# Mixer section: PSUM bank rotation for the gate_b/branch_b granules and re-ordering of the interleaved attention/gate step schedule

A Trainium2 kernel in raw Bass, reviewed for correctness before it was run.

## The reference

~~~python
import jax, jax.numpy as jnp
from jax import lax
import numpy as np
D_MODEL = 1024
BATCH = 1
SEQ = 512
DEPTH = 1
N_HEADS = 8
N_KV = 2
GQ = N_HEADS // N_KV
HD = 64
Q_WIDTH = N_HEADS * HD
KV_WIDTH = N_KV * HD
WINDOW = 128
BLK = 128
N_FGROUPS = 4
FG_DIM = 128
F_WIDTH = N_FGROUPS * FG_DIM
N_BUCKETS = 32
MAX_DIST = 128
D_FF = 2816
EPS = 1e-6
NEG = -1e30
IN_WIDTH = Q_WIDTH + 2 * KV_WIDTH + F_WIDTH + 2 * D_MODEL
kernel_name = "hybrid_window_gqa_fnet_gated_macaron"
def _rms(x, g):
    xf = x.astype(jnp.float32)
    y = xf * lax.rsqrt(jnp.mean(xf * xf, axis=-1, keepdims=True) + EPS)
    return (y * g.astype(jnp.float32)).astype(x.dtype)
def _swiglu(h, w_up, w_down):
    gate, up = jnp.split(h @ w_up, 2, axis=-1)
    return (jax.nn.silu(gate) * up) @ w_down
def _t5_bucket_and_rel():
    rel = (np.arange(3 * BLK)[None, :] - BLK) - np.arange(BLK)[:, None]
    half = N_BUCKETS // 2
    max_exact = half // 2
    ret = (rel > 0).astype(np.int32) * half
    n = np.abs(rel)
    n_safe = np.maximum(n, 1).astype(np.float32)
    large = max_exact + (np.log(n_safe / max_exact) / np.log(MAX_DIST / max_exact)
                         * (half - max_exact)).astype(np.int32)
    large = np.minimum(large, half - 1)
    bucket = ret + np.where(n < max_exact, n, large)
    return rel, bucket.astype(np.int32)
def _window_attention(q, k, v, sink, rel_bias):
    B, S = q.shape[0], q.shape[1]
    nb = S // BLK
    qb = q.reshape(B, nb, BLK, N_KV, GQ, HD).astype(jnp.float32)
    pad = ((0, 0), (BLK, BLK), (0, 0))
    kp = jnp.pad(k, pad).reshape(B, nb + 2, BLK, N_KV, HD)
    vp = jnp.pad(v, pad).reshape(B, nb + 2, BLK, N_KV, HD)
    def win(t):
        return jnp.concatenate([t[:, :-2], t[:, 1:-1], t[:, 2:]], axis=2).astype(jnp.float32)
    kw, vw = win(kp), win(vp)
    s = jnp.einsum('bnqkgd,bnjkd->bnkgqj', qb, kw) * (HD ** -0.5)
    rel, bucket = _t5_bucket_and_rel()
    bias = rel_bias.astype(jnp.float32)[bucket]
    bias = jnp.transpose(bias, (2, 0, 1)).reshape(N_KV, GQ, BLK, 3 * BLK)
    key_idx = np.arange(nb)[:, None] * BLK - BLK + np.arange(3 * BLK)[None, :]
    mask = (np.abs(rel) <= WINDOW)[None] & ((key_idx >= 0) & (key_idx < S))[:, None, :]
    mask = jnp.asarray(mask)[None, :, None, None]
    s = jnp.where(mask, s + bias, NEG)
    sk = sink.astype(jnp.float32).reshape(1, 1, N_KV, GQ, 1, 1)
    m = jnp.maximum(s.max(axis=-1, keepdims=True), sk)
    p = jnp.exp(s - m)
    w = p / (p.sum(axis=-1, keepdims=True) + jnp.exp(sk - m))
    o = jnp.einsum('bnkgqj,bnjkd->bnqkgd', w, vw)
    return o.reshape(B, S, Q_WIDTH).astype(q.dtype)
def _fourier_mix(f):
    B, S = f.shape[0], f.shape[1]
    fg = f.astype(jnp.float32).reshape(B, S, N_FGROUPS, FG_DIM)
    y = jnp.fft.fft2(fg, axes=(1, 3), norm="ortho").real
    return y.reshape(B, S, F_WIDTH).astype(f.dtype)
def setup_inputs(seed: int = 0) -> dict:
    key = jax.random.key(seed)
    ks = jax.random.split(key, 20)
    f32 = jnp.float32
    def w(k, shape, fan_in):
        return jax.random.normal(k, shape, f32) * (fan_in ** -0.5)
    def gain(k, shape):
        return 1.0 + 0.02 * jax.random.normal(k, shape, f32)
    return {
        "x": jax.random.normal(ks[0], (BATCH, SEQ, D_MODEL), f32),
        "g_ffn1": gain(ks[1], (DEPTH, D_MODEL)),
        "w_up1": w(ks[2], (DEPTH, D_MODEL, 2 * D_FF), D_MODEL),
        "w_down1": w(ks[3], (DEPTH, D_FF, D_MODEL), D_FF),
        "g_mix": gain(ks[4], (DEPTH, D_MODEL)),
        "w_in": w(ks[5], (DEPTH, D_MODEL, IN_WIDTH), D_MODEL),
        "b_gate": 0.01 * jax.random.normal(ks[6], (DEPTH, 2 * D_MODEL), f32),
        "sink": 0.5 * jax.random.normal(ks[7], (DEPTH, N_HEADS), f32),
        "rel_bias": 0.5 * jax.random.normal(ks[8], (N_BUCKETS, N_HEADS), f32),
        "w_branch_a": w(ks[9], (DEPTH, Q_WIDTH, D_MODEL), Q_WIDTH),
        "w_branch_b": w(ks[10], (DEPTH, F_WIDTH, D_MODEL), F_WIDTH),
        "w_out": w(ks[11], (DEPTH, D_MODEL, D_MODEL), D_MODEL),
        "g_ffn2": gain(ks[12], (DEPTH, D_MODEL)),
        "w_up2": w(ks[13], (DEPTH, D_MODEL, 2 * D_FF), D_MODEL),
        "w_down2": w(ks[14], (DEPTH, D_FF, D_MODEL), D_FF),
        "g_final": gain(ks[15], (D_MODEL,)),
    }
def reference(x, g_ffn1, w_up1, w_down1, g_mix, w_in, b_gate, sink, rel_bias,
              w_branch_a, w_branch_b, w_out, g_ffn2, w_up2, w_down2, g_final):
    o_q = Q_WIDTH
    o_k = o_q + KV_WIDTH
    o_v = o_k + KV_WIDTH
    o_f = o_v + F_WIDTH
    for l in range(DEPTH):
        x = x + 0.5 * _swiglu(_rms(x, g_ffn1[l]), w_up1[l], w_down1[l])
        h = _rms(x, g_mix[l])
        z = h @ w_in[l]
        q, k, v = z[..., :o_q], z[..., o_q:o_k], z[..., o_k:o_v]
        f = z[..., o_v:o_f]
        gates = jax.nn.sigmoid(z[..., o_f:] + b_gate[l])
        gate_a, gate_b = gates[..., :D_MODEL], gates[..., D_MODEL:]
        y_a = _window_attention(q, k, v, sink[l], rel_bias) @ w_branch_a[l]
        y_b = _fourier_mix(f) @ w_branch_b[l]
        x = x + (gate_a * y_a + gate_b * y_b) @ w_out[l]
        x = x + 0.5 * _swiglu(_rms(x, g_ffn2[l]), w_up2[l], w_down2[l])
    return _rms(x, g_final)
_drawn_inputs = setup_inputs
def setup_inputs(seed=0):
    import zlib
    import numpy as np
    out = dict(_drawn_inputs(seed))
    spreads = {}
    factors = {'g_ffn1': 6.11,
     'g_mix': 7.208,
     'b_gate': 64.0,
     'sink': 8.0,
     'g_ffn2': 7.717,
     'g_final': 8.168}
    for name, (base, spread) in spreads.items():
        noise = np.random.default_rng([zlib.crc32(name.encode()), seed]).standard_normal(out[name].shape)
        drawn = base * np.exp(spread * noise) if base else spread * noise
        out[name] = __import__('jax').numpy.asarray(drawn.astype(out[name].dtype))
    for name, factor in factors.items():
        out[name] = (out[name] * factor).astype(out[name].dtype)
    return out
~~~

## The kernel before

This version passed the check below.

Parts that the change does not touch are left out, as marked.

~~~python
from contextlib import ExitStack
import numpy as np
import concourse.bass as bass
from concourse import mybir
F32 = mybir.dt.float32
F32R = mybir.dt.float32r
ACT = mybir.ActivationFunctionType
ALU = mybir.AluOpType
P = 128
SEQ, D_MODEL, D_FF = 512, 1024, 2816
N_HEADS, N_KV, HD = 8, 2, 64
GQ = N_HEADS // N_KV
BLK = WINDOW = 128
N_BUCKETS, MAX_DIST = 32, 128
N_FGROUPS, FG_DIM = 4, 128
Q_WIDTH, KV_WIDTH, F_WIDTH = N_HEADS * HD, N_KV * HD, N_FGROUPS * FG_DIM
EPS, NEG = 1e-6, -1e30
DK = D_MODEL // P
FK = D_FF // P
TB = SEQ // P
SLOTS = 4
BANKS = 4
DOWN_TILES = [list(range(14, 20)), list(range(2, 8)), list(range(8, 14)), [20, 21, 0, 1]]
DOWN_PARTS = [len(tiles) for tiles in DOWN_TILES]
assert sorted(sum(DOWN_TILES, [])) == list(range(FK)) and len(DOWN_PARTS) == SLOTS
DIRECT = 6
PAIRS = FK - DIRECT
assert DIRECT % 2 == 0 and PAIRS % 2 == 0
UP_GRANULES = 2 * DIRECT + SLOTS * PAIRS
G_UP = [0, None]
G_DOWN = [UP_GRANULES, None]
G_F = G_DOWN[0] + SLOTS * DK
G_K = G_F + N_FGROUPS
G_V, G_Q = G_K + 1, G_K + 2
G_B = G_Q + GQ
G_A = G_B + 2 * DK
G_OUT = G_A + 2 * DK
G_UP[1] = G_OUT + DK
G_DOWN[1] = G_UP[1] + UP_GRANULES
G_WIN = [g + 2 * DIRECT for g in G_UP]
G_END = G_DOWN[1] + SLOTS * DK
O_UP = [0, None]
O_DOWN = [2 * DIRECT, None]
O_F = O_DOWN[0] + DK
O_K = O_F + N_FGROUPS
O_V, O_Q = O_K + 1, O_K + 2
O_B = O_Q + GQ
O_A = O_B + 2 * DK
O_OUT = O_A + 2 * DK
O_UP[1] = O_OUT + DK
O_DOWN[1] = O_UP[1] + 2 * DIRECT
NORM_FFN1, NORM_MIX, NORM_FFN2, NORM_FINAL = range(4)
B_SUM, B_RSTD = 4, 5
B_CH, B_POS = 4, 6
B_S = 4
B_PT, B_O = [2, 6], 3
B_B = [1, 0, 7]
HALF = SEQ // 2
T_B11, T_2, T_B21, T_4, T_1, T_3, T_B22, T_B12 = range(8)
T_HI_ORDER = [T_B11, T_1, T_B21, T_2, T_4, T_3, T_B22]
T_LO_ORDER = [T_B11, T_2, T_B21, T_4, T_1, T_3, T_B22]
HK = DK // 2
G0, G1, G2, G3 = range(4)
W_X, W_Y = [4, 5], [6, 7]
CONV = [7, 8, 9, 1, 2, 3, 4, 5, 6, 0, 10]
NPOS = SEQ // 2 + 2
CH_AT = TB * 2 * NPOS
TABLE = CH_AT + 2 * FG_DIM
X_BANKS = 6
X_ORDER = [("h", 0), ("w", 0), ("h", 1), ("h", 2), ("x", 0), ("h", 3), ("h", 4), ("x", 1), ("h", 5),
           ("h", 6), ("s", 0), ("h", 7), ("x", 2), ("w", 1), ("x", 3), ("x", 4), ("s", 1), ("s", 2),
           ("s", 3), ("x", 5), ("x", 6), ("x", 7), ("w", 2), ("s", 4), ("s", 5), ("s", 6), ("s", 7),
           ("w", 3)]
NREL = 2 * WINDOW + 1
ROWS = 4 * DK + 2 * DK
def t5_buckets():
    rel = np.arange(-WINDOW, WINDOW + 1)
    half = N_BUCKETS // 2
    max_exact = half // 2
    n = np.abs(rel)
    n_safe = np.maximum(n, 1).astype(np.float32)
    large = max_exact + (np.log(n_safe / max_exact) / np.log(MAX_DIST / max_exact)
                         * (half - max_exact)).astype(np.int32)
    large = np.minimum(large, half - 1)
    return (rel > 0).astype(np.int32) * half + np.where(n < max_exact, n, large)
def shape_constants():
    s, k = np.arange(SEQ)[:, None], np.arange(NPOS)[None, :]
    turn = 2 * np.pi * ((s * k) % SEQ) / SEQ
    scale = 1.0 / np.sqrt(SEQ * FG_DIM)
    pos = np.concatenate([np.cos(turn) * scale, -np.sin(turn) * scale], axis=1)
    pos = pos.reshape(TB, P, 2 * NPOS).transpose(1, 0, 2).reshape(P, CH_AT)
    c = np.arange(FG_DIM)
    turn = 2 * np.pi * ((c[:, None] * c[None, :]) % FG_DIM) / FG_DIM
    tables = np.concatenate([pos, np.cos(turn), np.sin(turn)], axis=1).astype(np.float32)
    onehot = np.zeros((N_BUCKETS, NREL + 1), np.float32)
    onehot[t5_buckets(), NREL - 1 - np.arange(NREL)] = 1.0
    return {"tables": tables, "onehot": onehot}
def window(nb):
    blocks = [TB - 1 - j for j in (nb + 1, nb, nb - 1) if 0 <= j < TB]
    return blocks, blocks[0] - (TB - 2 - nb)
MIXER = """
    f 0; f 1; f 2; f 3; channels 0; k; v; positions 0; channels 1; q 0; positions 1; channels 2; q 1;
    positions 2; channels 3; q 2; turn_v; positions 3; q 3;
    scores 0 0; scores 0 1; gate_b 0 0 0; gate_b 0 0 1; scores 0 2; scores 0 3; max 0; gate_b 0 0 2; exp 0;
    scores 1 0; normalize 0; gate_b 0 0 3; gate_b 0 1 0; scores 1 1; turn 0 0; turn 0 1; scores 1 2;
    gate_b 0 1 1; values 0 0; scores 1 3; max 1; values 0 1; exp 1; normalize 1; gate_b 0 1 2; gate_b 0 1 3;
    branch_b 0 0 0; sigmoid 0;
    scores 2 0; scores 2 1; turn 1 0; branch_b 0 0 1; turn 1 1; branch_b 0 1 0; values 1 0; values 1 1;
    scores 2 2; scores 2 3; max 2; take_b 0 0; exp 2; normalize 2; branch_b 0 1 1; gate_b 1 0 0; gate_b 1 0 1;
    take_b 0 1; gate_b 1 0 2; gate_b 1 0 3; turn 2 0; turn 2 1;
    scores 3 0; scores 3 1; gate_b 1 1 0; values 2 0; turn 2 2; values 2 1; scores 3 2; scores 3 3; max 3;
    exp 3; normalize 3; gate_b 1 1 1; gate_b 1 1 2; gate_b 1 1 3; values 2 2; sigmoid 1;
    scores 4 0; branch_b 1 0 0; turn 3 0; turn 3 1; scores 4 1; branch_b 1 0 1; values 3 0; turn 3 2;
    values 3 1; scores 4 2; scores 4 3; max 4; exp 4; take_b 1 0; branch_b 1 1 0; normalize 4; values 3 2;
    branch_b 1 1 1; gate_b 2 0 0;
    scores 5 0; scores 5 1; take_b 1 1; gate_b 2 0 1; turn 4 0; turn 4 1; gate_b 2 0 2; gate_b 2 0 3;
    values 4 0; values 4 1; turn 4 2; scores 5 2; scores 5 3; max 5; exp 5; normalize 5; gate_b 2 1 0;
    values 4 2; gate_b 2 1 1; gate_b 2 1 2; gate_b 2 1 3; branch_b 2 0 0; turn 5 0; turn 5 1;
    scores 6 0; scores 6 1; values 5 0; turn 5 2; values 5 1; scores 6 2; scores 6 3; max 6; exp 6;
    branch_b 2 0 1; values 5 2; normalize 6; branch_b 2 1 0; branch_b 2 1 1; sigmoid 2; take_b 2 0; take_b 2 1;
    gate_b 3 0 0; gate_b 3 0 1; turn 6 0;
    scores 7 0; turn 6 1; gate_b 3 0 2; scores 7 1; values 6 0; scores 7 2; scores 7 3; values 6 1; max 7;
    exp 7; normalize 7; gate_b 3 0 3; gate_b 3 1 0; gate_b 3 1 1; gate_b 3 1 2; gate_b 3 1 3; turn 7 0;
    turn 7 1; branch_b 3 0 0; branch_b 3 0 1; values 7 0; branch_b 3 1 0; values 7 1; branch_b 3 1 1;
    sigmoid 3; take_b 3 0; take_b 3 1;
"""
def mixer_schedule():
    words = [step.split() for step in MIXER.replace("\n", " ").split(";") if step.strip()]
    return [(kind, *map(int, numbers)) for kind, *numbers in words]
def granule_tiles(g):
    for down in G_DOWN:
        if down <= g < down + SLOTS * DK:
            return DOWN_PARTS[(g - down) % SLOTS]
    if G_B <= g < G_A and (g - G_B) % SLOTS >= 2 or G_A <= g < G_OUT and (g - G_A) % 2:
        return GQ
    return DK
def landed(g):
    return 16 * (g // SLOTS + 1 - PAIRS * sum(g >= down for down in G_DOWN))
def window_count(q, group):
    if group == G3:
        return SLOTS * (q + 1) - (q == PAIRS - 1)
    if group == G0:
        return SLOTS * q - 1 if q else 0
    return SLOTS * q + group
def turn_index(u, b):
    return sum(len(window(v // N_KV)[0]) for v in range(u)) + b
def build(nc, io):
    x, out = io["x"], io["out"]
    w_up = [io["w_up1"][0].rearrange("(k p) n -> p k n", p=P), io["w_up2"][0].rearrange("(k p) n -> p k n", p=P)]
    w_down = [io["w_down1"][0].rearrange("(k p) n -> p k n", p=P), io["w_down2"][0].rearrange("(k p) n -> p k n", p=P)]
    w_in = io["w_in"][0].rearrange("(k p) n -> p k n", p=P)
    w_a = io["w_branch_a"][0]
    w_b = io["w_branch_b"][0].rearrange("(k p) n -> p k n", p=P)
    w_out = io["w_out"][0].rearrange("(k p) n -> p k n", p=P)
    bias_rows = nc.dram_tensor("bias_rows", [N_HEADS, SEQ], F32, kind="Internal").ap()
    steps = mixer_schedule()
    with ExitStack() as ctx:
        base = 16512
        at = [base]
        TILE_AT = SEQ * 4
        def place(name, shape, dt, offset=None):
            here = at[0] if offset is None else offset
            size = int(np.prod(shape[1:])) * 4
            t = nc.alloc_sbuf_tensor_at(name, shape, dt, offset=here)
            if offset is None:
                at[0] = here + (size + 31) // 32 * 32
            return t, here, (size + 31) // 32 * 32
        even_t, _, _ = place("even_t", [P, NPOS], F32)
        consts, _, _ = place("consts", [P, ROWS], F32)
        warm, _, _ = place("warm", [P, 2], F32)
        sink, _, _ = place("sink", [P, N_HEADS], F32)
        half, _, _ = place("half", [P, TB], F32)
        var, _, _ = place("var", [P, TB], F32)
        rinv, _, _ = place("rinv", [P, TB], F32)
        mx, _, _ = place("mx", [P, 2, GQ], F32)
        negm, _, _ = place("negm", [P, 2, GQ], F32)
        sdiff, _, _ = place("sdiff", [P, 2, GQ], F32)
        psumr, _, _ = place("psumr", [P, 2, GQ], F32)
        esink, _, _ = place("esink", [P, 2, GQ], F32)
        den, _, _ = place("den", [P, 2, GQ], F32)
        rden, _, _ = place("rden", [P, 2, GQ], F32)
        at[0] = (at[0] + TILE_AT - 1) // TILE_AT * TILE_AT
        xT, _, _ = place("xT", [P, DK * SEQ], F32)
        h_hi, h_at, _ = place("h_hi", [P, DK * SEQ], F32R)
        h_lo, _, _ = place("h_lo", [P, DK * SEQ], F32R)
        t_sum, _, _ = place("t_sum", [P, 8, HK, HALF], F32, h_at)
        t_lo, _, _ = place("t_lo", [P, 7, HK, HALF], F32R, h_at)
        raw, _, _ = place("raw", [P, SLOTS, DK, P], F32)
        w_hi, _, _ = place("w_hi", [P, SLOTS, DK, P], F32R)
        w_lo, _, _ = place("w_lo", [P, SLOTS, DK, P], F32R)
        rstd, _, _ = place("rstd", [P, SEQ], F32)
        ssum, ssum_at, _ = place("ssum", [P, SEQ], F32)
        sq, _, _ = place("sq", [P, 2, SEQ], F32)
        p1_t, _, p1_size = place("p1_t", [P, 2, HALF], F32, ssum_at)
        u2_t, _, u2_size = place("u2_t", [P, 2, HALF], F32, ssum_at + p1_size)
        u3_t, _, _ = place("u3_t", [P, HALF], F32, ssum_at + p1_size + u2_size)
        ga_t, _, _ = place("ga_t", [P, SEQ], F32)
        gb_t, _, _ = place("gb_t", [P, SEQ], F32)
        ua_t, ua_at, _ = place("ua_t", [P, SEQ], F32)
        ub_t, _, _ = place("ub_t", [P, SEQ], F32)
        bias_row, br_at, _ = place("bias_row", [N_HEADS, SEQ], F32)
        assert br_at + SEQ * 4 == ua_at + 3 * SEQ * 4
        gate_t, up_t = [ga_t, gb_t], [ua_t, ub_t]
        s_a, _, _ = place("s_a", [P, GQ, 3 * BLK], F32, ssum_at)
        s_b, _, _ = place("s_b", [P, GQ, 3 * BLK], F32, ua_at)
        s_t = [s_a, s_b]
        y_t, _, _ = place("y_t", [P, SEQ], F32)
        rows = y_t
        ident, _, _ = place("ident", [P, P], F32)
        ones, _, _ = place("ones", [P, P], F32)
        assert at[0] % (TILE_AT // 2) == 0
        a_hi, act_at, a_size = place("a_hi", [P, FK * SEQ], F32R)
        a_lo, al_at, _ = place("a_lo", [P, FK * SEQ], F32R)
        a_t, _, _ = place("a_t", [P, FK * SEQ], F32, al_at)
        hf_at = al_at + (FK - 2 * DK) * SEQ * 4
        assert FK - 2 * DK >= DIRECT
        hf_hi, _, _ = place("hf_hi", [P, DK * SEQ], F32R, hf_at)
        hf_lo, _, _ = place("hf_lo", [P, DK * SEQ], F32R, hf_at + DK * SEQ * 4)
        t_hi, _, t_size = place("t_hi", [P, 7, HK, HALF], F32R, act_at)
        raw_b, _, raw_size = place("raw_b", [P, SLOTS, DK, P], F32, act_at + t_size)
        assert t_size + raw_size <= a_size
        pair_raw = [raw_b, raw]
        assert at[0] <= nc.sbuf_usable_end, (at[0], nc.sbuf_usable_end)
        act_end = at[0]
        x_rows, _, xr_size = place("x_rows", [P, TB, D_MODEL], F32, act_at)
        gain_rows, gr_at, gr_size = place("gain_rows", [DK, P], F32, h_at)
        table_b, tb_at, tb_size = place("table_b", [N_BUCKETS, N_HEADS], F32, gr_at + gr_size)
        onehot, _, _ = place("onehot", [N_BUCKETS, NREL + 1], F32, tb_at + tb_size)
        here = [act_at]
        def reuse(name, shape, dt):
# ... lines 231 to 256 left out
        banks = [ctx.enter_context(nc.psum_tensor(f"bank{i}", [P, SEQ], F32)) for i in range(8)]
        def sem(name):
            return ctx.enter_context(nc.semaphore(name))
# ... lines 260 to 431 left out
        def _(act):
# ... lines 433 to 615 left out
            for r in range(2):
# ... lines 617 to 631 left out
                for step in steps:
# ... lines 633 to 654 left out
                    elif kind == "q":
# ... lines 656 to 660 left out
                        last.then_inc(proj_hi_ready, 1)
                    elif kind == "turn_v":
                        act.wait_ge(v_turned, 1)
                        copy(v_hi[:, :, :], banks[B_CH][:, :]).then_inc(v_hi_ready, 1)
                    elif kind == "channels":
                        grp = step[1]
                        for i in range(2):
                            act.wait_ge(ab_done, 2 * grp + i + 1)
                            copy(ab_hi[:, 2 * i:2 * i + 2, :], banks[B_CH + i][:, :]).then_inc(ab_hi_ready, 1)
                    elif kind == "positions":
                        grp = step[1]
                        act.wait_ge(even_done, grp + 1)
# ... lines 673 to 676 left out
                        copy(fy_hi[:, grp, :], y_t[:, :]).then_inc(y_hi_ready, 1)
                    elif kind == "exp":
                        u = step[1]
                        width = len(window(u // N_KV)[0]) * BLK
# ... lines 681 to 685 left out
                        nc.scalar.activation(esink[:, u % 2, :], sdiff[:, u % 2, :], ACT.Exp).then_inc(exp_ready, 1)
                    elif kind == "turn":
                        t = turn_index(*step[1:])
                        act.wait_ge(pt_done, t + 1)
                        if t >= 2:
                            act.wait_ge(pt_used, t - 1)
                        copy(pt_hi[:, t % 2, :], banks[B_PT[t % 2]][:, :]).then_inc(pt_hi_ready, 1)
                    elif kind == "values":
                        u, b = step[1:]
                        nb, kv = u // N_KV, u % N_KV
                        if b == len(window(nb)[0]) - 1:
                            rows_v = slice(kv * HD, (kv + 1) * HD)
                            act.wait_ge(pt_used, turn_index(u, b) + 1)
                            copy(qo_hi[rows_v, :, nb * BLK:(nb + 1) * BLK],
                                 banks[B_O][rows_v, :].rearrange("p (c q) -> p c q", c=GQ)
                                 ).then_inc(o_hi_ready, 1)
                    elif kind == "gate_b" and step[3] == 3:
                        split_hi(G_B + SLOTS * step[1] + step[2] + SLOTS)
                    elif kind == "sigmoid":
                        pair = step[1]
                        for i in range(2):
                            b = 5 * DK + 2 * pair + i
                            act.wait_ge(out_read, O_B + SLOTS * pair + i + 1)
                            nc.scalar.activation(gate_t[i][:, :], gate_t[i][:, :], ACT.Sigmoid,
                                                 bias=consts[:, b:b + 1]).then_inc(gate_ready, 1)
                    elif kind == "branch_b" and step[3] == 1:
                        split_hi(G_B + SLOTS * step[1] + 2 + step[2] + SLOTS)
                def mix(pair, n=SLOTS):
# ... lines 714 to 749 left out
        def _(dve):
# ... lines 751 to 976 left out
            for r in range(2):
# ... lines 978 to 988 left out
                for step in steps:
# ... lines 990 to 1016 left out
                    elif kind == "q":
# ... lines 1018 to 1026 left out
                        last.then_inc(proj_lo_ready, 1)
                    elif kind == "turn_v":
                        dve.wait_ge(v_hi_ready, 1)
                        lo(v_lo[:, :, :], banks[B_CH][:, :].rearrange("p (t d) -> p t d", t=TB),
                           v_hi[:, :, :]).then_inc(v_lo_ready, 1)
                    elif kind == "channels":
                        grp = step[1]
                        for i in range(2):
                            dve.wait_ge(ab_hi_ready, 2 * grp + i + 1)
                            lo(ab_lo[:, 2 * i:2 * i + 2, :],
                               banks[B_CH + i][:, :].rearrange("p (t d) -> p t d", t=2),
                               ab_hi[:, 2 * i:2 * i + 2, :]).then_inc(ab_lo_ready, 1)
                    elif kind == "positions":
                        grp, h = step[1], SEQ // 2
                        dve.wait_ge(odd_done, grp + 1)
# ... lines 1042 to 1047 left out
                        lo(fy_lo[:, grp, :], y_t[:, :], fy_hi[:, grp, :]).then_inc(y_lo_ready, 1)
                    elif kind == "scores":
                        u, c = step[1:]
                        nb, kv, b = u // N_KV, u % N_KV, u % 2
# ... lines 1052 to 1057 left out
                        vec.tensor_tensor_reduce(
                            out=s_t[b][:, c, 0:width], in0=banks[B_S + c % 2][:, 0:width],
                            in1=bias[:, GQ * kv + c, w0 * BLK:w0 * BLK + width], scale=1.0, scalar=NEG,
                            op0=ALU.add, op1=ALU.max, accum_out=mx[:, b, c:c + 1]).then_inc(s_read, 1)
                    elif kind == "max":
                        u = step[1]
                        b, kv = u % 2, u % N_KV
                        sk = sink[:, GQ * kv:GQ * (kv + 1)]
                        dve.wait_ge(s_read, GQ * (u + 1))
                        vec.tensor_tensor(mx[:, b, :], mx[:, b, :], sk, ALU.max).then_inc(max_ready, 1)
                        dve.wait_ge(max_ready, 3 * u + 1)
                        vec.tensor_scalar(negm[:, b, :], mx[:, b, :], -1.0, None, ALU.mult).then_inc(max_ready, 1)
                        vec.tensor_tensor(sdiff[:, b, :], sk, mx[:, b, :], ALU.subtract).then_inc(max_ready, 1)
                    elif kind == "normalize":
                        u = step[1]
                        b = u % 2
# ... lines 1074 to 1082 left out
                        last.then_inc(probs_ready, 1)
                    elif kind == "turn":
                        t = turn_index(*step[1:])
                        dve.wait_ge(pt_hi_ready, t + 1)
                        lo(pt_lo[:, t % 2, :], banks[B_PT[t % 2]][:, :], pt_hi[:, t % 2, :]).then_inc(pt_lo_ready, 1)
                    elif kind == "values":
                        u, b = step[1:]
                        nb, kv = u // N_KV, u % N_KV
                        if b == len(window(nb)[0]) - 1:
                            rows_v, cols = slice(kv * HD, (kv + 1) * HD), slice(nb * BLK, (nb + 1) * BLK)
                            dve.wait_ge(o_hi_ready, u + 1)
                            lo(qo_lo[rows_v, :, cols],
                               banks[B_O][rows_v, :].rearrange("p (c q) -> p c q", c=GQ),
                               qo_hi[rows_v, :, cols]).then_inc(o_lo_ready, 1)
                    elif kind == "gate_b" and step[3] == 3:
                        g, i = G_B + SLOTS * step[1] + step[2], step[2]
                        split_lo(g + SLOTS)
                        dve.wait_ge(w_used, g + 1)
                        bank = banks[B_B[(g - G_B) % 3]]
                        if step[1]:
                            dve.wait_ge(out_read, O_B + g - G_B - 1)
                        vec.tensor_tensor(gate_t[i][:, :], bank[:, :], rstd[:, :], ALU.mult).then_inc(out_read, 1)
                    elif kind == "branch_b" and step[3] == 1:
                        pair, i = step[1:3]
                        split_lo(G_B + SLOTS * pair + 2 + i + SLOTS)
                    elif kind == "take_b":
                        pair, i = step[1:]
                        dve.wait_ge(w_used, G_B + SLOTS * pair + 2 + i + 1)
                        dve.wait_ge(gate_ready, 2 * pair + i + 1)
                        bank = banks[B_B[(SLOTS * pair + 2 + i) % 3]]
                        vec.tensor_tensor(tile(mix_b, 2 * pair + i), bank[:, :], gate_t[i][:, :],
                                          ALU.mult).then_inc(out_read, 1)
# ... lines 1115 to 1195 left out
        def _(pe):
# ... lines 1197 to 1349 left out
            def ffn_down(r, it, first=False, last=False, n=2 * SLOTS):
                for c in range(2):
# ... lines 1352 to 1357 left out
                    for j in range(SLOTS):
                        g = G_DOWN[r] + SLOTS * c + j
                        if first and c == 0:
                            if j == 1:
                                last_product(r, PAIRS - 1)
                            need = len(CONV) * r + 1 + max(CONV.index(i // 2) for i in DOWN_TILES[j])
                            pe.wait_ge(a_hi_ready, need)
                            pe.wait_ge(a_lo_ready, need)
# ... lines 1366 to 1369 left out
            for r in range(2):
# ... lines 1371 to 1374 left out
                pair_frame(r, 1)
                with pe.Fori(0, PAIRS // 2 - 1) as it:
                    pair_frame(r, 2, it)
                    pair_frame(r, 3, it)
                ffn_down(r, 0, first=True)
                with pe.Fori(1, DK // 2 - r) as it:
                    ffn_down(r, it)
                if r == 1:
                    ffn_down(r, DK // 2 - 1, last=True)
                    break
                for step in steps:
                    kind = step[0]
                    if kind == "f":
                        grp = step[1]
                        o = O_F + grp
                        pe.wait_ge(out_read, o - 1 if grp < 2 else o - 3)
                        granule(G_F + grp, banks[o % BANKS][:, :], h_parts, by_tile=grp == 0,
                                x_ready_at=h_ready(NORM_MIX) if grp == 0 else None)
                        if grp == 0:
                            sum_squares(NORM_MIX)
                        if grp == 1:
                            spread_factors(NORM_MIX)
                    elif kind in ("k", "v", "q"):
                        i = {"k": 0, "v": 1, "q": 2}[kind] + (step[1] if kind == "q" else 0)
                        o = O_K + i
                        pe.wait_ge(out_read, o - 3)
                        granule(G_K + i, banks[o % BANKS][:, :], h_parts)
                    elif kind == "turn_v":
                        pe.wait_ge(out_read, O_V + 1)
                        pe.wait_ge(ab_lo_ready, 2 * N_FGROUPS)
                        for t in range(TB):
                            mm = nc.tensor.transpose(banks[B_CH][:, t * P:(t + 1) * P], ua_t[:, t * P:(t + 1) * P],
                                                     ident[:, :])
                        mm.then_inc(v_turned, 1)
                    elif kind == "channels":
                        grp = step[1]
                        pe.wait_ge(proj_lo_ready, grp + 1)
                        if grp == 0:
                            pe.wait_ge(tab_lo_ready, 1)
                        else:
                            pe.wait_ge(ab_lo_ready, 2 * grp)
                        ch = slice(CH_AT, CH_AT + 2 * FG_DIM)
                        for t in range(TB):
                            tok = slice(t * P, (t + 1) * P)
                            o_ap = banks[B_CH + t // 2][:, (t % 2) * 2 * FG_DIM:(t % 2 + 1) * 2 * FG_DIM]
                            mm = passes(o_ap, [((fy_hi[:, grp, tok], fy_lo[:, grp, tok]),
                                                (tab_hi[:, ch], tab_lo[:, ch]))])
                            if t % 2:
                                mm.then_inc(ab_done, 1)
                    elif kind == "positions":
                        grp = step[1]
                        pe.wait_ge(ab_lo_ready, 2 * grp + 2)
                        if grp:
                            pe.wait_ge(y_ready, 2 * grp)
                        for odd in range(2):
                            pairs = []
                            for t in range(TB):
                                c0 = slice(odd * FG_DIM, (odd + 1) * FG_DIM)
                                k0 = (2 * t + odd) * NPOS
                                pairs.append(((ab_hi[:, t, c0], ab_lo[:, t, c0]),
                                              (tab_hi[:, k0:k0 + NPOS], tab_lo[:, k0:k0 + NPOS])))
                            passes(banks[B_POS + odd][:, 0:NPOS], pairs).then_inc(odd_done if odd else even_done, 1)
                    elif kind == "scores":
                        u, c = step[1:]
                        nb, kv = u // N_KV, u % N_KV
                        blocks, _ = window(nb)
                        keys = slice(blocks[0] * BLK, (blocks[-1] + 1) * BLK)
                        q = slice(nb * BLK, (nb + 1) * BLK)
                        if u == 0:
                            pe.wait_ge(proj_lo_ready, N_FGROUPS + 2 + c)
                            pe.wait_ge(v_lo_ready, 1)
                        if GQ * u + c >= 2:
                            pe.wait_ge(s_read, GQ * u + c - 1)
                        s_bank = banks[B_S + c % 2][:, 0:len(blocks) * BLK]
                        nc.tensor.matmul(s_bank, q_of[kv][:, c, q], kp_hi[:, kv, keys], start=True, stop=False)
                        nc.tensor.matmul(s_bank, q_of[kv][:, c, q], kp_lo[:, kv, keys], start=False,
                                         stop=True).then_inc(s_done, 1)
                    elif kind == "turn":
                        u, b = step[1:]
                        t = turn_index(u, b)
                        pe.wait_ge(probs_ready, u + 1)
                        if t >= 2:
                            pe.wait_ge(pt_lo_ready, t - 1)
                        elif t == 0:
                            pe.wait_ge(out_read, O_Q + 1)
                            pe.wait_ge(y_ready, 2 * N_FGROUPS)
                        for c in range(GQ):
                            mm = nc.tensor.transpose(banks[B_PT[t % 2]][:, c * BLK:(c + 1) * BLK],
                                                     s_t[u % 2][:, c, b * BLK:(b + 1) * BLK], ident[:, :])
                        mm.then_inc(pt_done, 1)
                    elif kind == "values":
                        u, b = step[1:]
                        t = turn_index(u, b)
                        blocks, _ = window(u // N_KV)
                        blk = blocks[b]
                        if t == 0:
                            pe.wait_ge(out_read, O_Q + 2)
                        if b == 0 and u >= 1:
                            pe.wait_ge(o_lo_ready, u)
                        o_bank = banks[B_O][:, :]
                        pe.wait_ge(pt_hi_ready, t + 1)
                        nc.tensor.matmul(o_bank, v_hi[:, blk, :], pt_hi[:, t % 2, :], start=b == 0, stop=False)
                        nc.tensor.matmul(o_bank, v_lo[:, blk, :], pt_hi[:, t % 2, :], start=False, stop=False)
                        pe.wait_ge(pt_lo_ready, t + 1)
                        nc.tensor.matmul(o_bank, v_hi[:, blk, :], pt_lo[:, t % 2, :], start=False,
                                         stop=b == len(blocks) - 1).then_inc(pt_used, 1)
                    elif kind == "gate_b":
                        pair, i, quarter = step[1:]
                        n = SLOTS * pair + i
                        if quarter == 0:
                            pe.wait_ge(out_read, O_B + n - 2 if n else O_B)
                        granule(G_B + n, banks[B_B[n % 3]][:, :], h_parts, first=quarter == 0, last=quarter == 3,
                                tiles=range(2 * quarter, 2 * quarter + 2), done=quarter == 3)
                    elif kind == "branch_b":
                        pair, i, half_ = step[1:]
                        n = SLOTS * pair + 2 + i
                        if half_ == 0:
                            pe.wait_ge(out_read, O_B + n - 2)
                            if n == 2:
                                pe.wait_ge(y_ready, 2 * N_FGROUPS)
                            pe.wait_ge(y_lo_ready, N_FGROUPS)
                        granule(G_B + n, banks[B_B[n % 3]][:, :],
                                lambda k: (fy_hi[:, k, :], fy_lo[:, k, :]), first=half_ == 0, last=half_ == 1,
                                tiles=range(2 * half_, 2 * half_ + 2), done=half_ == 1)
                with pe.Fori(0, DK // 2) as pair:
                    pe.wait_ge(pt_lo_ready, turn_index(TB * N_KV, 0))
                    for j in range(SLOTS):
                        if j == 1:
                            pe.wait_ge(o_lo_ready, TB * N_KV)
                        o = O_A + j
                        pe.wait_ge(out_read, o - 3 + SLOTS * pair)
                        granule(G_A + j, banks[o % BANKS][:, :],
                                (lambda k: (qo_hi[:, k, :], qo_lo[:, k, :])) if j % 2 else h_parts,
                                it=pair, n=SLOTS)
                def mixed_ready(k):
                    if k == 0 or k == DK - 1:
                        need = DK - 1 if k == 0 else DK
                        pe.wait_ge(m_hi_ready, need)
                        pe.wait_ge(m_lo_ready, need)
                for j in range(DK):
                    o = O_OUT + j
                    pe.wait_ge(out_read, o - 3)
                    granule(G_OUT + j, banks[o % BANKS][:, :], lambda k: (tile(m_hi, k), tile(m_lo, k)),
                            x_ready_at=mixed_ready if j == 0 else None, by_tile=j == 0)
            def finish(h):
                pe.wait_ge(sum_added, (DK - 1) * (NORM_FINAL + 1) - 1)
                if h:
                    pe.wait_ge(var_ready, NORM_FINAL + 1)
                for last_one in (False, True):
                    if last_one:
                        pe.wait_ge(last_squared, h + 1)
                    for t in (2 * h, 2 * h + 1):
                        squares = sq[:, 1, t * P:(t + 1) * P] if last_one else ssum[:, t * P:(t + 1) * P]
                        mm = nc.tensor.matmul(banks[B_SUM][:, 2 * t:2 * t + 2], squares, ones[:, 0:2],
                                              start=not last_one and t == 2 * h, stop=last_one and t == 2 * h + 1)
                mm.then_inc(sum_done, 1)
                pe.wait_ge(last_scaled, h + 1)
                pe.wait_ge(y_rows_ready, DK - 2 + h)
                for t in (2 * h, 2 * h + 1):
                    mm = nc.tensor.transpose(banks[7][:, t * P:(t + 1) * P], gate_t[1][:, t * P:(t + 1) * P],
                                             ident[:, :])
                mm.then_inc(y_turned, 1)
            pe.wait_ge(out_read, O_DOWN[1] + DK - 2)
            for h in range(2):
                for j in range(SLOTS):
                    def parts(k, tiles=DOWN_TILES[j]):
                        cols = slice(tiles[k] * SEQ + h * HALF, tiles[k] * SEQ + (h + 1) * HALF)
                        return a_hi[:, cols], a_lo[:, cols]
                    mm = granule(G_END - SLOTS + j, banks[last_bank(h)][:, h * HALF:(h + 1) * HALF], parts,
                                 first=j == 0, last=j == SLOTS - 1, done=False)
                    if j == SLOTS - 1:
                        mm.then_inc(last_done, 1)
                    if h == 0 and j == 1:
                        turn_rows(DK - 2, 0)
                    if h == 1 and j == 1:
                        finish(0)
            finish(1)
INPUTS = ["x", "g_ffn1", "w_up1", "w_down1", "g_mix", "w_in", "b_gate", "sink", "rel_bias", "w_branch_a",
          "w_branch_b", "w_out", "g_ffn2", "w_up2", "w_down2", "g_final"]
def kernel(**inputs):
    import concourse.bacc as bacc
    from concourse.bass_utils import run_bass_kernel_spmd
    nc = bacc.Bacc("TRN2", target_bir_lowering=False, num_devices=1)
    arrays, io = {}, {}
    host = {name: np.ascontiguousarray(inputs[name]) for name in INPUTS}
    host.update(shape_constants())
    for name, a in host.items():
        arrays[f"in_{name}_dram"] = a
        io[name] = nc.dram_tensor(f"in_{name}_dram", a.shape, mybir.dt.from_np(a.dtype), kind="ExternalInput").ap()
    io["out"] = nc.dram_tensor("out_dram", (1, SEQ, D_MODEL), F32, kind="ExternalOutput").ap()
    build(nc, io)
    r = run_bass_kernel_spmd(nc, [arrays], core_ids=[0])
    return r.results[0]["out_dram"]
~~~

## The change

The change tightens the interleaving of window attention with the gate and Fourier-branch matmuls, so that the tensor engine has independent work while the vector and scalar engines process scores. The first two score products move ahead of the last q projection, and several `values` steps move behind the next `scores` steps. The rotation of banks for the gate granules starts with bank 0 instead of bank 1. The first gate granule can then start once q 2 is read, without waiting for q 3, and the start waits of the first two granules are adapted to match.

~~~diff
--- before.py
+++ after.py
@@ -53,9 +53,9 @@
 B_SUM, B_RSTD = 4, 5
 B_CH, B_POS = 4, 6
 B_S = 4
 B_PT, B_O = [2, 6], 3
-B_B = [1, 0, 7]
+B_B = [0, 1, 7]
 HALF = SEQ // 2
 T_B11, T_2, T_B21, T_4, T_1, T_3, T_B22, T_B12 = range(8)
 T_HI_ORDER = [T_B11, T_1, T_B21, T_2, T_4, T_3, T_B22]
 T_LO_ORDER = [T_B11, T_2, T_B21, T_4, T_1, T_3, T_B22]
@@ -99,26 +99,25 @@
     blocks = [TB - 1 - j for j in (nb + 1, nb, nb - 1) if 0 <= j < TB]
     return blocks, blocks[0] - (TB - 2 - nb)
 MIXER = """
     f 0; f 1; f 2; f 3; channels 0; k; v; positions 0; channels 1; q 0; positions 1; channels 2; q 1;
-    positions 2; channels 3; q 2; turn_v; positions 3; q 3;
-    scores 0 0; scores 0 1; gate_b 0 0 0; gate_b 0 0 1; scores 0 2; scores 0 3; max 0; gate_b 0 0 2; exp 0;
+    positions 2; channels 3; q 2; turn_v; positions 3; scores 0 0; scores 0 1; q 3;
+    gate_b 0 0 0; scores 0 2; scores 0 3; max 0; gate_b 0 0 1; gate_b 0 0 2; exp 0;
     scores 1 0; normalize 0; gate_b 0 0 3; gate_b 0 1 0; scores 1 1; turn 0 0; turn 0 1; scores 1 2;
-    gate_b 0 1 1; values 0 0; scores 1 3; max 1; values 0 1; exp 1; normalize 1; gate_b 0 1 2; gate_b 0 1 3;
-    branch_b 0 0 0; sigmoid 0;
-    scores 2 0; scores 2 1; turn 1 0; branch_b 0 0 1; turn 1 1; branch_b 0 1 0; values 1 0; values 1 1;
-    scores 2 2; scores 2 3; max 2; take_b 0 0; exp 2; normalize 2; branch_b 0 1 1; gate_b 1 0 0; gate_b 1 0 1;
+    gate_b 0 1 1; values 0 0; scores 1 3; max 1; gate_b 0 1 2; values 0 1; exp 1; normalize 1; gate_b 0 1 3; branch_b 0 0 0; sigmoid 0;
+    scores 2 0; scores 2 1; turn 1 0; branch_b 0 0 1; turn 1 1; branch_b 0 1 0; values 1 0; scores 2 2; scores 2 3;
+    values 1 1; max 2; take_b 0 0; exp 2; normalize 2; branch_b 0 1 1; gate_b 1 0 0; gate_b 1 0 1;
     take_b 0 1; gate_b 1 0 2; gate_b 1 0 3; turn 2 0; turn 2 1;
-    scores 3 0; scores 3 1; gate_b 1 1 0; values 2 0; turn 2 2; values 2 1; scores 3 2; scores 3 3; max 3;
-    exp 3; normalize 3; gate_b 1 1 1; gate_b 1 1 2; gate_b 1 1 3; values 2 2; sigmoid 1;
+    scores 3 0; scores 3 1; gate_b 1 1 0; values 2 0; turn 2 2; scores 3 2; scores 3 3; values 2 1; max 3;
+    exp 3; normalize 3; gate_b 1 1 1; gate_b 1 1 2; values 2 2; gate_b 1 1 3; sigmoid 1;
     scores 4 0; branch_b 1 0 0; turn 3 0; turn 3 1; scores 4 1; branch_b 1 0 1; values 3 0; turn 3 2;
-    values 3 1; scores 4 2; scores 4 3; max 4; exp 4; take_b 1 0; branch_b 1 1 0; normalize 4; values 3 2;
+    scores 4 2; scores 4 3; values 3 1; max 4; exp 4; take_b 1 0; branch_b 1 1 0; normalize 4; values 3 2;
     branch_b 1 1 1; gate_b 2 0 0;
-    scores 5 0; scores 5 1; take_b 1 1; gate_b 2 0 1; turn 4 0; turn 4 1; gate_b 2 0 2; gate_b 2 0 3;
-    values 4 0; values 4 1; turn 4 2; scores 5 2; scores 5 3; max 5; exp 5; normalize 5; gate_b 2 1 0;
+    scores 5 0; scores 5 1; take_b 1 1; gate_b 2 0 1; turn 4 0; turn 4 1; gate_b 2 0 2; values 4 0; gate_b 2 0 3;
+    turn 4 2; values 4 1; scores 5 2; scores 5 3; max 5; exp 5; normalize 5; gate_b 2 1 0;
     values 4 2; gate_b 2 1 1; gate_b 2 1 2; gate_b 2 1 3; branch_b 2 0 0; turn 5 0; turn 5 1;
-    scores 6 0; scores 6 1; values 5 0; turn 5 2; values 5 1; scores 6 2; scores 6 3; max 6; exp 6;
-    branch_b 2 0 1; values 5 2; normalize 6; branch_b 2 1 0; branch_b 2 1 1; sigmoid 2; take_b 2 0; take_b 2 1;
+    scores 6 0; scores 6 1; branch_b 2 0 1; values 5 0; turn 5 2; scores 6 2; scores 6 3; values 5 1; max 6; exp 6;
+    branch_b 2 1 0; values 5 2; normalize 6; branch_b 2 1 1; sigmoid 2; take_b 2 0; take_b 2 1;
     gate_b 3 0 0; gate_b 3 0 1; turn 6 0;
     scores 7 0; turn 6 1; gate_b 3 0 2; scores 7 1; values 6 0; scores 7 2; scores 7 3; values 6 1; max 7;
     exp 7; normalize 7; gate_b 3 0 3; gate_b 3 1 0; gate_b 3 1 1; gate_b 3 1 2; gate_b 3 1 3; turn 7 0;
     turn 7 1; branch_b 3 0 0; branch_b 3 0 1; values 7 0; branch_b 3 1 0; values 7 1; branch_b 3 1 1;
@@ -1481,9 +1480,9 @@
                     elif kind == "gate_b":
                         pair, i, quarter = step[1:]
                         n = SLOTS * pair + i
                         if quarter == 0:
-                            pe.wait_ge(out_read, O_B + n - 2 if n else O_B)
+                            pe.wait_ge(out_read, O_B + n - 2 if n > 1 else O_B - 1 + n)
                         granule(G_B + n, banks[B_B[n % 3]][:, :], h_parts, first=quarter == 0, last=quarter == 3,
                                 tiles=range(2 * quarter, 2 * quarter + 2), done=quarter == 3)
                     elif kind == "branch_b":
                         pair, i, half_ = step[1:]
~~~

## The check

The check is the build for the chip, then a run in the instruction-level simulator with its race detector on. The run must end, and the outputs must be finite and agree with the reference within bounds. The ways it can end:

A. it passes
B. a data race: two accesses to the same memory (SBUF, PSUM or DRAM) that nothing orders, a PSUM bank conflict among them
C. a semaphore race: a wait that different increments can meet, or an increment or clear that is not ordered with a wait and can change what the wait sees
D. deadlock or hang: instructions wait on each other for ever, whether the build finds the cycle, the simulator stops, or the run times out
E. NaN or inf turns up in an output or on the way
F. wrong values: finite, but they differ from the reference by more than the check allows
G. a read of memory that was never written or still holds another tile's data, or an access out of bounds
H. the build refuses the kernel: no space, an operand or instruction that the hardware rules do not allow, or a check of the builder such as low-precision accumulation
I. the chip stops the program with an error

## The review, before the run

Constants used below: G_B=118, G_A=134, O_K=24, O_Q=26, O_B=30, O_A=46, BANKS=4. Projections land in bank `o % BANKS`, so q 0..3 (o=26..29) use banks 2, 3, 0, 1.

**Entry into the new rotation.** n=0 now writes bank 0 and waits `O_B - 1 + n` = 29, which means q 2 (o=28) was read. n=1 writes bank 1 and waits 30, which means q 3 was read. n=2 stays on bank 7 with its `y_ready` wait. Safe.

**Inside the rotation.** For n≥3 the previous user of the bank is n-3. The wait `O_B + n - 2` is exactly the count after its read. DVE bumps `out_read` in n order: each `take_b` still precedes the next pair's gate read. Safe for n=3..15, and all sites index `B_B` the same way.

**Exit from the rotation.** The loop after the steps is unchanged: `o = O_A + j`, `pe.wait_ge(out_read, o - 3 + SLOTS * pair)`, bank `o % BANKS`. At pair 0:
- j=0 uses bank 2, after `pt_lo_ready` 20.
- j=1 uses bank 3, after `o_lo_ready` 8.
- j=2 has o=48, bank 0, and waits `out_read` ≥ 45.
- j=3 has o=49, bank 1, and waits `out_read` ≥ 46.

The last granules are n=13 (`B_B[1]`), n=14 (`B_B[2]`) and n=15 (`B_B[0]`). Their reads bring `out_read` to 44, 45 and 46.
- With `[1, 0, 7]`, n=15 sat in bank 1, covered by j=3's 46. n=13 sat in bank 0, covered by j=2's 45.
- With `[0, 1, 7]`, n=15 sits in bank 0. j=2 waits only for 45, which is `take_b 3 0`. `take_b 3 1`, the DVE read of bank 0, brings the count to 46 and is not awaited.

Other edges that might order j=2 after `take_b 3 1`:
- Its low weights (G_A+2) are split by DVE at `branch_b 3 0 1`, through `split_lo(G_B + SLOTS * pair + 2 + i + SLOTS)`. That is before `take_b 3 1` in DVE order. The ACT split is placed at the same step.
- `pt_lo_ready` and `o_lo_ready` come from turn 7 1 and values 7 1, both earlier on DVE.
- Operands are `h_parts`, ready long before.

No visible edge closes it. The PE write of bank 0 and the DVE read of bank 0 are unordered, over the same partitions and columns. In time, j=0 (eight tiles) and j=1 (four tiles) probably give DVE room to finish, so the numbers may well be right. A detector that works from ordering would still report it. The Trainium skill's PSUM page says two engines on one bank and quadrant at once are a hardware error and that PSUM must be guarded by semaphore.

**Scores before q 3.** `scores 0 0` and `0 1` need `proj_lo_ready` 6 and 7, from q 0 and q 1. `scores 0 3` needs 9, from q 3, which still precedes it on PE and DVE. Banks 4/5 are free after `v_lo_ready` and `ab_lo_ready`. `s_a` aliases `ssum`/`sq`. The q staging buffer is in omitted lines, so a clash there is a small residual doubt.

**Moved `values` steps.** `scores 3 2` needs `s_read` 13, from DVE `scores 3 0`. ACT turn t=6 needs `pt_used` 5, from `values 2 0`, still ahead of it. t=7 and t=8 need 6 and 7, from `values 2 1` and `2 2`, both earlier. Units 4 and 5 follow the same pattern. Bank 3 reuse is held by `o_lo_ready`. No cycle found.

**Moved `branch_b 2 0 1`.** The splits of G_B+14 come earlier on ACT and DVE, but PE finishes n=10 earlier too. n=11 waits 39, which is n=8 read. Safe.

**Numerics, shapes, space.** Accumulation order within each granule is unchanged, and there are no new tiles or instruction types.

Least trusted place: the hand-over of bank 0 from n=15 to the j=2 granule of the branch-A loop.

A 0.09, B 0.82, C 0.02, D 0.03, E 0.005, F 0.02, G 0.005, H 0.005, I 0.005

Forecast: B

## The result

The version failed with a data race.

~~~text
PsumBankConflict: PSUM bank conflict (core 0): PE WRITE(bank0) and the earlier DVE READ(bank0) both use PSUM bank 0, partitions 0-31, and nothing orders them: the earlier instruction is DVE instruction #569 and engine PE is only synchronized with DVE instructions through #568. Two engines may not access one 2048-byte PSUM bank within the same 32-partition quadrant at the same time, reads included and whether or not their bytes overlap (here partitions 0-127 on DVE and 0-127 on PE): the bank is one single-ported RAM per partition and the hardware does not arbitrate. On trn2 the NEFF runs to completion and NRT reports TRAINIUM_NC_ERROR_TYPE_PSUM_COLLISION (NRT_EXEC_COMPLETED_WITH_ERR, code 1004), a colliding read can return corrupted data and a colliding Activation or DVE write is mostly dropped; measured for every pairing of a PE write, an Activation read or write and a DVE read or write in one block, clean across quadrants and across banks. Order the two with a semaphore wait, or put them on different banks. (neuron-cc's scheduler fences such pairs, in a pass concourse does not run; Tile serializes the accesses to each PSUM bank.)
Prior Instruction I-2844 : DVE TensorTensor wait:S[gate_ready]>=8 out=[dt.float32@mix_b_114_set+3584:[[4096, 128], [1, 512]]] in=[dt.float32@bank0_set:[[512, 128], [1, 512]], dt.float32@gb_t_78_set:[[512, 128], [1, 512]]] op=AluOpType.mult  update:S[out_read]++1
Current Instruction I-6041 :  PE Matmult wait:S[w_hi_ready]>=R[PE_tmp_6038] out=[dt.float32@bank0_set:[[512, 128], [1, 512]]] in=[dt.float32r@h_hi_64_set:[[4096, 128], [1, 512]], dt.float32r@w_hi_69_set:[[4096, 128], [1, 128]]] start_tensor_calc=True stop_tensor_calc=False tile_size=(128, 128) tile_position=(0, 0) 
~~~

## The repair

A later version passed the same check. Against the failing version:

~~~diff
--- before.py
+++ after.py
@@ -1495,19 +1495,19 @@
                         granule(G_B + n, banks[B_B[n % 3]][:, :],
                                 lambda k: (fy_hi[:, k, :], fy_lo[:, k, :]), first=half_ == 0, last=half_ == 1,
                                 tiles=range(2 * half_, 2 * half_ + 2), done=half_ == 1)
                 with pe.Fori(0, DK // 2) as pair:
                     pe.wait_ge(pt_lo_ready, turn_index(TB * N_KV, 0))
                     for j in range(SLOTS):
                         if j == 1:
                             pe.wait_ge(o_lo_ready, TB * N_KV)
                         o = O_A + j
-                        pe.wait_ge(out_read, o - 3 + SLOTS * pair)
+                        pe.wait_ge(out_read, o - (2 if j == 2 else 3) + SLOTS * pair)
                         granule(G_A + j, banks[o % BANKS][:, :],
                                 (lambda k: (qo_hi[:, k, :], qo_lo[:, k, :])) if j % 2 else h_parts,
                                 it=pair, n=SLOTS)
                 def mixed_ready(k):
                     if k == 0 or k == DK - 1:
                         need = DK - 1 if k == 0 else DK
                         pe.wait_ge(m_hi_ready, need)
                         pe.wait_ge(m_lo_ready, need)
                 for j in range(DK):
~~~

## Why

**Cause.** The line `B_B = [0, 1, 7]` changes which bank the last gate and branch granules leave behind. The loop after the schedule still carries waits that fit `[1, 0, 7]`.

**Arithmetic.** O_A is 46. The last three granules are n=13, 14 and 15. DVE reads them in that order, which brings `out_read` to 44, 45 and 46. The read of n=15 is `take_b 3 1`.

In the branch-A loop PE uses bank `o % BANKS` and runs `pe.wait_ge(out_read, o - 3 + SLOTS * pair)`. On trip 0:
- j=2 has o=48, bank 0, and waits for 45.
- j=3 has o=49, bank 1, and waits for 46.

With `[1, 0, 7]`, n=15 was in bank 1, where j=3 waited for 46. n=13 was in bank 0, read at count 44, below j=2's 45. With `[0, 1, 7]` the two swap. n=15 is in bank 0, and j=2 may start at 45, one read too early.

**Match with the message.** The earlier instruction waits `S[gate_ready]>=8`, which is `2 * pair + i + 1` for pair 3, i 1. It writes `mix_b` at 3584 = 7 × 512, so tile `2 * pair + i` = 7. It reads `bank0` and increments `out_read`. That is `take_b 3 1`.

The PE instruction writes `bank0` with `start_tensor_calc=True` and reads `h_hi`, which fits the even granule j=2. On later trips the old wait is at least 49, which already implies 46, so only trip 0 is exposed.

"Only synchronized with DVE instructions through #568" fits `take_b 3 0`, the step just before, whose increment makes 45. The message does not print #568, so its identity is inferred.

No other edge shown closes the gap. The waits on `pt_lo_ready` and `o_lo_ready`, and the low-weight split for G_A+2 at `branch_b 3 0 1`, all come from DVE work before `take_b 3 1`.

**Repair.** One line changes: `pe.wait_ge(out_read, o - (2 if j == 2 else 3) + SLOTS * pair)`. On trip 0, j=2 now waits for 46, the increment made by `take_b 3 1` itself. This orders the write after the read, so it cures the race and does not merely silence the check.

On later trips the wait is one stricter than the bank needs. At pair 1, j=2 waits for 50, by the numbering the read of the previous trip's j=3, where 49 would free bank 0; the DVE side of this loop is not printed. j=3's own wait has the same value, so it adds nothing now. PE has already issued that earlier j=3, and the passing run shows no deadlock.

**Unrelated lines.** The reordered `MIXER` steps and the new start wait `O_B - 1 + n` stay in the repaired version, which passed. The tail of the schedule that feeds this hand-over was not changed.

**Not settled.** No output comparison is shown for the failing version. Whether its numbers were right, and whether the two accesses met in time, remains open. A special wait for trip 0 alone would keep the later trips as loose as before; not run.

## On a chip

The harm is real if the two accesses overlap in time: the Trainium skill's PSUM page reports that a TensorE write and a VectorE access to one bank and quadrant raise `PSUM_COLLISION` (status 1004) and that colliding reads mostly return wrong data. Here the corrupted read would be the one feeding tile 7 of `mix_b`. A PE write that landed before the read would also replace the data that the read needs. Nothing shown says whether either happens on a chip; PE runs the j=0 and j=1 granules before it reaches bank 0, which may give DVE time but gives no order.

## The review in hindsight

The review was right in letter, place and mechanism. The deciding step followed the new rotation past its last granule into code that the diff does not touch: "With `[0, 1, 7]`, n=15 sits in bank 0. j=2 waits only for 45, which is `take_b 3 0`." Putting bank, read count and wait value side by side for both permutations showed that the old constants fitted only the old order.

It then looked for another edge, through the low-weight split, `pt_lo_ready` and `o_lo_ready`, and found each one earlier on DVE than `take_b 3 1`. The message confirms this: PE was synchronized one DVE instruction short.

It also kept the possible slack in time apart from ordering, and so did not let "probably" stand in for a semaphore. The entry to the rotation was judged safe, no cycle was found in the moved `values` steps, and the moved `scores` steps were left with a small doubt about the q staging buffer; the later version, which keeps all of them, passed.

## What to carry to other kernels

When a bank rotation is permuted, check both ends: the phase that hands banks in and the phase that takes them over, even where the second is not edited. For each bank, list the count at which its last reader finishes and compare it with the count that the next writer waits for; being one short is enough for a conflict. Other work that lies between the read and the next write is not by itself ordering: the Trainium skill's PSUM page asks for a semaphore guard per bank and quadrant.
